# A change to a kernel

A Trainium2 kernel in raw Bass. Each change is traced through the code before it is run; then its result is given, and at the end why.

## The inputs

From the reference program:

~~~python
D_MODEL = 1024
BATCH = 1
SEQ = 512
DEPTH = 2
CHUNK = 64
EPS = 1e-6
ATT_HEAD_DIM = 64
ATT_Q_HEADS = 8
ATT_KV_HEADS = 2
ATT_GROUP = ATT_Q_HEADS // ATT_KV_HEADS
WINDOW = 128
SGU_BLOCK = 128
SGU_GROUPS = 8
SGU_GROUP_DIM = 64
SGU_WIDTH = SGU_GROUPS * SGU_GROUP_DIM
Q_W = ATT_Q_HEADS * ATT_HEAD_DIM
KV_W = ATT_KV_HEADS * ATT_HEAD_DIM
IN_W = Q_W + 2 * KV_W + 2 * SGU_WIDTH
MIX_W = Q_W + SGU_WIDTH
D_FF = 4 * D_MODEL
kernel_name = "hybrid_swa_sink_alibi_gmlp_block"
_drawn_inputs = setup_inputs
def setup_inputs(seed: int = 0) -> dict:
    key = jax.random.key(seed)
    ks = jax.random.split(key, 12)
    f32 = jnp.float32
    x = jax.random.normal(ks[0], (BATCH, SEQ, D_MODEL), f32)
    norm_mix = 1.0 + 0.05 * jax.random.normal(ks[1], (DEPTH, D_MODEL), f32)
    w_in = jax.random.normal(ks[2], (DEPTH, D_MODEL, IN_W), f32) * D_MODEL ** -0.5
    sinks = 0.5 * jax.random.normal(ks[3], (DEPTH, ATT_Q_HEADS), f32)
    w_s = jax.random.normal(ks[4], (DEPTH, SGU_GROUPS, SGU_BLOCK, SGU_BLOCK), f32) * SGU_BLOCK ** -0.5
    b_s = 1.0 + 0.1 * jax.random.normal(ks[5], (DEPTH, SGU_GROUPS, SGU_BLOCK), f32)
    w_o = jax.random.normal(ks[6], (DEPTH, MIX_W, D_MODEL), f32) * MIX_W ** -0.5
    norm_ffn = 1.0 + 0.05 * jax.random.normal(ks[7], (DEPTH, D_MODEL), f32)
    w_up = jax.random.normal(ks[8], (DEPTH, D_MODEL, D_FF), f32) * D_MODEL ** -0.5
    w_down = jax.random.normal(ks[9], (DEPTH, D_FF, D_MODEL), f32) * D_FF ** -0.5
    norm_final = 1.0 + 0.05 * jax.random.normal(ks[10], (D_MODEL,), f32)
    return {"x": x, "norm_mix": norm_mix, "w_in": w_in, "sinks": sinks,
            "w_s": w_s, "b_s": b_s, "w_o": w_o, "norm_ffn": norm_ffn,
            "w_up": w_up, "w_down": w_down, "norm_final": norm_final}
def setup_inputs(seed=0):
    import zlib
    import numpy as np
    out = dict(_drawn_inputs(seed))
    spreads = {}
    factors = {'sinks': 6.901}
    for name, (base, spread) in spreads.items():
        noise = np.random.default_rng([zlib.crc32(name.encode()), seed]).standard_normal(out[name].shape)
        drawn = base * np.exp(spread * noise) if base else spread * noise
        out[name] = __import__('jax').numpy.asarray(drawn.astype(out[name].dtype))
    for name, factor in factors.items():
        out[name] = (out[name] * factor).astype(out[name].dtype)
    return out
~~~

## The kernel

This version passes the check below. Parts that the changes do not touch are left out, as marked.

~~~python
from contextlib import ExitStack
import concourse.bass as bass
from concourse import mybir
F32 = mybir.dt.float32
F32R = mybir.dt.float32r
ALU = mybir.AluOpType
ACT = mybir.ActivationFunctionType
AX = mybir.AxisListType
P = 128
DEPTH = 2
SEQ = 512
D = 1024
KC = D // P
CHUNK = 64
NCH = SEQ // CHUNK
HD = 64
HQ = 8
NT = SEQ // P
GROUPS = 8
FF = 4 * D
QUARTERS = FF // D
# ... lines 22 to 25 left out
HALF = SEQ // 2
A12, A11, A22, F1, F7, F2, F5, F6, A21 = range(9)
FACTORS = 7
M3, M4, M2, M1, M6, M5, M7 = range(7)
PRODUCTS = ((A11, 0, ((0, 0, 1), (1, 0, 1))), (A22, 1, ((0, 1, 1), (1, 1, 1))), (F2, 2, ((1, 1, 1), (1, 0, -1))),
            (F1, 0, ((0, 1, 1), (1, 0, 1))), (F6, 1, ((1, 0, 1),)), (F5, 2, ((0, 0, 1), (0, 1, -1))),
            (F7, 0, ((0, 1, 1),)))
READ_BEFORE = {M1: M3, M6: M4, M5: M2, M7: M1}
# ... lines 34 to 87 stand in the diff
    return True
LOWS_BY_DVE = [0]
# ... lines 90 to 128 stand in the diff
            return ctx.enter_context(nc.sbuf_tensor(name, shape, dt))
        def sem(name):
            return ctx.enter_context(nc.semaphore(name))
        whi = sb("whi", [P, SLOTS, D], F32R)
        wlo = sb("wlo", [P, SLOTS, D], F32R)
# ... lines 134 to 156 stand in the diff
        xlo = sb("xlo", [P, KC, SEQ], F32R)
# ... lines 158 to 178 left out
        sspart = sb("sspart", [P, 2])
# ... lines 180 to 186 stand in the diff
        const_landed = sem("const_landed")
# ... lines 188 to 195 left out
        w_used = sem("w_used")
# ... lines 197 to 202 left out
        xlo_ready = sem("xlo_ready")
        tile_done = sem("tile_done")
        x_added = sem("x_added")
# ... lines 206 to 217 left out
        vband_taken = sem("vband_taken")
# ... lines 219 to 226 stand in the diff
        gelu_ready = sem("gelu_ready")
# ... lines 228 to 233 left out
        vn_ready = sem("vn_ready")
# ... lines 235 to 242 stand in the diff
        weights_summed = sem("weights_summed")
# ... lines 244 to 251 left out
        def bank(l, i):
            return banks[i ^ 4 if l % 2 else i]
        def mixbuf(pr):
            return (vt if pr % 2 else kt)[:, CHUNK:]
# ... lines 256 to 258 left out
            return hid[:, 4 * (i % 2):4 * (i % 2) + 4, :].rearrange("p f k -> p (f k)")
# ... lines 260 to 266 stand in the diff
            if low_by_vector(n):
                engine.wait_ge(low_by_dve, LOWS_BY_DVE[n + 1])
            else:
                engine.wait_ge(low_by_pool, n + 1 - LOWS_BY_DVE[n + 1])
        block = ctx.enter_context(nc.Block())
        @block.sync
        def _(sp):
            def load(row, slot):
                sp.dma_start(raw_at(slot), weights[row]).then_inc(raw_landed[slot], 16)
            def load_mix(l, pos):
                if pos >= 4:
                    wait_low(sp, nth(l, pos - 4))
                elif l:
                    wait_low(sp, nth(l - 1, down_pos(QUARTERS - 1, M7 if pos < 2 else M6, pos % 2)))
                load(l * LAYER_ROWS + pos, mix_slot(pos))
            def load_up(l, q, i):
# ... lines 283 to 302 stand in the diff
                if n:
                    sp.wait_ge(xn_ready, n * NT)
                sp.dma_start(gbc[:, :], gains[n:n + 1, :].broadcast_to([P, D])).then_inc(gain_landed, 16)
            def load_gate(l):
                lo, hi = slice(0, CHUNK), slice(CHUNK, P)
# ... lines 308 to 316 left out
            sp.dma_start(bias[:, :, :].rearrange("p c k -> p (c k)"), alibi).then_inc(const_landed, 16)
            for r in range(2):
# ... lines 319 to 330 stand in the diff
                    for r in (M2, M5, M3, M4, M6, M7):
# ... lines 332 to 346 left out
        def _(pool):
            pool.memset(eps[:, 0:1], EPS)
            pool.memset(eps[:, 1:2], 4 * EPS).then_inc(eps_set, 1)
            def low(n):
                pool.wait_ge(whi_ready, n + 1)
# ... lines 352 to 364 stand in the diff
                    for r in (M3, M4, M6, M7):
# ... lines 366 to 368 left out
        def _(pe):
            def three(o, hi, lo, n, wc, tokens, first, last, weights_move):
                s = n % SLOTS
                if weights_move:
                    pe.matmul(o, hi[:, tokens], wlo[:, s, wc], start=first, stop=False)
                    pe.matmul(o, hi[:, tokens], whi[:, s, wc], start=False, stop=False)
                    return pe.matmul(o, lo[:, tokens], whi[:, s, wc], start=False, stop=last)
                pe.matmul(o, wlo[:, s, wc], hi[:, tokens], start=first, stop=False)
                pe.matmul(o, whi[:, s, wc], hi[:, tokens], start=False, stop=False)
                return pe.matmul(o, whi[:, s, wc], lo[:, tokens], start=False, stop=last)
# ... lines 379 to 386 left out
            def turn(norm, i):
                l = norm // 2
                pe.wait_ge(xn_ready, norm * NT + i + 1)
                if i >= 2:
                    pe.wait_ge(xlo_ready, norm * 8 + (i - 2) * 2 + 2)
                for b in range(2):
                    for c in range(4):
                        mm = pe.transpose(turn_bank(l, i, b)[:, tok(c)], xn(i)[:, tok(4 * b + c)], ident[:, :])
                    mm.then_inc(turned, 1)
            def gate_values(l, s4, places):
                n = nth(l, GV_POS + s4)
                wait_low(pe, n)
                for i in places:
# ... lines 400 to 404 left out
                    for b in range(2):
                        mm = three(bank(l, 4 + i)[:, :], xhi[:, 2 * s4 + b, :], xlo[:, 2 * s4 + b, :], n,
                                   slice(b * 512, (b + 1) * 512), tokens, s4 == 0 and b == 0, s4 == 3 and b == 1, True)
                    if i == NT - 1:
# ... lines 409 to 459 stand in the diff
                            product_banks(l, q, r, k)
                        mm = product_step(l, q, r, j, k)
                        if k == 0 and j == PAIRS - 1:
                            mm.then_inc(tile_done, 1)
                    if j % 2:
                        mm.then_inc(w_used, 1)
            def last_products(l, q, after):
                for k in range(2):
# ... lines 468 to 473 stand in the diff
                            if k == 0 and j == PAIRS - 1:
                                mm.then_inc(tile_done, 1)
                            if k == 1 and j % 2:
                                mm.then_inc(w_used, 1)
                        after(2 * k + r - M5)
# ... lines 479 to 524 left out
            def mix_positions(l, pr):
                pe.wait_ge(pt_taken, l * 8 + (pr + 1))
                for t in range(NT):
                    for r in range(2):
                        g = 2 * pr + r
                        mm = pe.matmul(sgu_bank(l, pr)[r * HD:(r + 1) * HD, tok(t)],
                                       gv[:, t, g * HD:(g + 1) * HD], wst[:, g, :], start=True, stop=True)
# ... lines 532 to 538 stand in the diff
                            mm = pe.matmul(bank(l, 4 + b)[part, (n % 2) * 256:(n % 2 + 1) * 256],
                                           vband[:, n, part], band[:, 2 * half:2 * half + 2, n, :],
                                           start=True, stop=True)
# ... lines 542 to 550 stand in the diff
                return columns(bank(l, up_bank(q, i)), nth(l, up_pos(q, i)), xhi, xlo, tokens)
# ... lines 552 to 558 left out
            for l in range(DEPTH):
# ... lines 560 to 601 left out
                def turn_others(kc):
                    if kc == 2:
                        turn_probs(l, 2)
                    if kc == 5:
# ... lines 606 to 621 stand in the diff
                up(l, 0, 2, early)
                for m in range(3):
                    up(l, 0, m, late).then_inc(w_used, 1)
# ... lines 625 to 635 left out
        def _(act):
# ... lines 637 to 646 stand in the diff
                    elif r in (M2, M5):
                        act.wait_ge(raw_landed[slot], 16 * block_loads(l, q, r, g))
# ... lines 649 to 652 left out
                if n >= SLOTS:
                    act.wait_ge(w_used, n - SLOTS + 1)
                act.activation(whi[:, n % SLOTS, :], raw_at(slot), ACT.Copy).then_inc(whi_ready, 1)
            def squares(norm, i):
# ... lines 657 to 668 stand in the diff
                act.activation(rt[:, c:c + 1], ss[:, c:c + 1], ACT.Sqrt, scale=1.0 / D, bias=eps[:, 0:1]) \
                    .then_inc(root_ready, 1)
            def turned_high(norm, i):
                l, t = norm // 2, order(norm)[i]
                for b in range(2):
                    act.wait_ge(turned, norm * 8 + i * 2 + b + 1)
                    act.copy(xhi[:, 4 * b:4 * b + 4, tok(t)],
                             turn_bank(l, i, b)[:, :].rearrange("p (c k) -> p c k", c=4)).then_inc(xhi_ready, 1)
# ... lines 677 to 693 left out
            for l in range(DEPTH):
                def hi(pos):
                    high(nth(l, pos))
# ... lines 697 to 725 left out
                def take_values():
                    for nh in range(2):
                        act.wait_ge(vband_filled, l * 2 + (nh + 1))
                        act.copy(vband[:, 4 * nh:4 * nh + 4, :],
                                 bank(l, 4 + nh)[:, :].rearrange("p (n k) -> p n k", n=4)).then_inc(vband_taken, 1)
                def take_turned(ci):
                    c = C_ORDER[ci]
                    for f in range(2 * ci, 2 * ci + 2):
# ... lines 734 to 746 stand in the diff
                gelu_square(2)
# ... lines 748 to 781 left out
# ... lines 782 to 816 stand in the diff
                    high(first)
# ... lines 818 to 823 left out
                    squares(norm, 3)
# ... lines 825 to 831 stand in the diff
                    act.activation(z[:, i % 2, :], bank(l, up_bank(q, i))[:, :], ACT.Relu).then_inc(relu_ready, 1)
# ... lines 833 to 838 left out
                def a11_high(q, j):
                    act.wait_ge(hid_ready, (l * QUARTERS + q) * KC + 2 * j + 1)
                    act.copy(fhi[:, 0, j, :], hid[:, A11, :]).then_inc(hid_hi, 1)
# ... lines 842 to 876 left out
        def _(dve):
# ... lines 878 to 883 left out
            def normed(norm, i):
                t, c = order(norm)[i], norm * NT + i
                close(norm, i)
                if i >= 2:
                    dve.wait_ge(turned, norm * 8 + (i - 2) * 2 + 2)
                dve.scalar_tensor_tensor(xn(i), xt[:, t, :], rr[:, c:c + 1], gbc[:, :], ALU.mult, ALU.mult) \
                    .then_inc(xn_ready, 1)
            def turned_low(norm, i):
                l, t = norm // 2, order(norm)[i]
                for b in range(2):
                    dve.wait_ge(xhi_ready, norm * 8 + i * 2 + b + 1)
                    dve.tensor_tensor(xlo[:, 4 * b:4 * b + 4, tok(t)],
                                      turn_bank(l, i, b)[:, :].rearrange("p (c k) -> p c k", c=4),
                                      xhi[:, 4 * b:4 * b + 4, tok(t)], ALU.subtract).then_inc(xlo_ready, 1)
            def low(n):
                dve.wait_ge(whi_ready, n + 1)
                dve.tensor_tensor(wlo[:, n % SLOTS, :], raw_at(raw_slot(n)), whi[:, n % SLOTS, :], ALU.subtract) \
                    .then_inc(low_by_dve, 1)
# ... lines 902 to 914 left out
            for l in range(DEPTH):
# ... lines 916 to 987 left out
                def mixed(pr):
                    dve.wait_ge(sgu_filled, l * 4 + (pr + 1))
                    if pr >= 2:
                        dve.wait_ge(sgu_ready, l * 4 + (pr - 1))
                    dve.tensor_tensor(mixbuf(pr).rearrange("p (t i) -> p t i", t=NT),
                                      sgu_bank(l, pr)[:, :].rearrange("p (t i) -> p t i", t=NT),
                                      bsb[:, pr:pr + 1, :].broadcast_to([P, NT, P]), ALU.add).then_inc(sgu_taken, 1)
# ... lines 995 to 1014 stand in the diff
                dve.memset(kt[:, 0:CHUNK], 0.0)
                dve.memset(vt[:, 0:CHUNK], 0.0).then_inc(pads_set, 1)
# ... lines 1017 to 1054 left out
                product(0)
# ... lines 1056 to 1089 stand in the diff
                    dve.tensor_tensor(flo[:, 0, j, :], hid[:, A11, :], fhi[:, 0, j, :], ALU.subtract).then_inc(hid_lo, 1)
                def factors(q, j):
                    dve.wait_ge(hid_ready, (l * QUARTERS + q) * KC + 2 * j + 2)
# ... lines 1093 to 1105 left out
                def low_down(q, r, g):
# ... lines 1107 to 1114 stand in the diff
                        dve.wait_ge(tile_done, tiled_down(l, q, r))
                    else:
                        dve.wait_ge(w_used, nth(l, down_pos(q, r, 1)) + 1)
# ... lines 1118 to 1127 left out
                def add_both(q, r):
# ... lines 1129 to 1133 left out
                    for row, col, sign in PRODUCTS[r][2]:
                        wait_block(q, r, 1, row, col)
                        block = xt[:, 2 * row:2 * row + 2, col * 512:(col + 1) * 512]
# ... lines 1137 to 1142 stand in the diff
                    factors(q, 0)
# ... lines 1144 to 1175 left out
                    if q < QUARTERS - 1:
# ... lines 1177 to 1180 left out
                        low_up(q + 1, 2)
# ... lines 1182 to 1202 stand in the diff
                dve.scalar_tensor_tensor(xt[:, t, :], xt[:, t, :], rr[:, c:c + 1], gbc[:, :], ALU.mult, ALU.mult) \
# ... lines 1204 to 1218 left out
def kernel(**inputs):
# ... lines 1220 to 1223 left out
    L = DEPTH
    qw, kvw, sw = HQ * HD, 2 * HD, GROUPS * HD
# ... lines 1226 to 1229 left out
    at = [qw, qw + kvw, qw + 2 * kvw, qw + 2 * kvw + sw, qw + 2 * kvw + 2 * sw]
    k_cols, v_cols, u_cols, gv_cols = (w_in[:, :, s:e] for s, e in zip(at, at[1:]))
# ... lines 1232 to 1242 stand in the diff
    mlp = np.concatenate([up, down], axis=2).reshape(L, -1, P, D)
    stream = np.concatenate([gv_part, tiles(k_cols), tiles(q_cols), tiles(v_cols), tiles(u_cols), wo, mlp],
                            axis=1).reshape(L * LAYER_ROWS, P, D)
# ... lines 1246 to 1271 left out
~~~

## The check

Each version is built for the chip and then run in the instruction-level simulator with its race detector on. The run must end, and the outputs must be finite and agree with the reference within bounds. A version can fail by a data race, a semaphore race, a deadlock, NaN or inf, wrong values, a read of memory that it has not written, or a refusal by the build. The simulator fills memory that was never written with NaN and refuses most reads of bytes that still belong to an earlier tile.

## Change 1, to the kernel above

~~~diff
--- before.py
+++ after.py
@@ -34,54 +34,69 @@
 PAIRS = KC // 2
 UP_ORDER = (0, 4, 1, 5, 2, 6, 3, 7)
 UP_BANKS = ((2, 3, 0, 1), (1, 3, 0, 2))
-GV_POS, K_POS, Q_POS, V_POS, U_POS, WO_POS, MLP_POS = 0, 4, 5, 9, 10, 14, 22
+GV_POS, K_POS, Q_POS, V_POS, U_POS, WO_POS, MLP_POS = 0, 4, 5, 9, 10, 14, 28
 PER_QUARTER = KC + 2 * len(PRODUCTS)
 PER_LAYER = MLP_POS + QUARTERS * PER_QUARTER
 SLOTS = 5
 WARM = 6
 REWARM = 2
-RAW_SLOTS = 8
+RAW_SLOTS = 10
 B11, B12, B21, B22 = range(4)
 PRODUCT_SLOT = (0, 2, 4, 4, 0, 6, 2)
+WO_SLOT = (0, 2, 0, 0, 8, 2, 0)
 PRODUCT_BLOCKS = ((B11, B21), (B22, B12), (B12,), None, (B11, B12), (B21,), (B22, B21))
-MIX_LOADS = (5, 5, 6, 6, 0, 0, 0, 0)
-QUARTER_LOADS = (4, 4, 4, 4, 1, 1, 1, 1)
+MIX_LOADS = (6, 6, 6, 6, 0, 0, 0, 0, 1, 1)
+QUARTER_LOADS = (4, 4, 4, 4, 1, 1, 1, 1, 0, 0)
+WO_LOADS = {0: 4, 1: 5, 2: 5, 4: 1, 5: 6, 6: 6}
+WO_ADDS = (2, 2, 1, 1, 0, 0, 0, 0, 1, 1)
 QUARTER_ADDS = 2
 QUARTER_ROWS = 2 * KC
-LAYER_ROWS = MLP_POS + QUARTERS * QUARTER_ROWS
-MIX_PAIRS = ((4, 5), (6, 0), (1, 2), (3, 7))
+MLP_ROW = WO_POS + KC
+LAYER_ROWS = MLP_ROW + QUARTERS * QUARTER_ROWS
+WO_PAIRS = (1, 0, 2, 3, 1, 2, 3)
+WO_READ_BEFORE = {M6: M3, M5: M2, M7: M1}
 C_ORDER = (0, 2, 1, 3)
+ATTEND_ORDER = (2, 3, 0, 1)
 NORMS = 2 * DEPTH + 1
 def nth(l, pos):
     return l * PER_LAYER + pos
 def up_pos(q, i):
     return MLP_POS + q * PER_QUARTER + i
 def down_pos(q, r, g):
-    return MLP_POS + q * PER_QUARTER + KC + 2 * r + g
-def wo_pos(h, g):
-    return WO_POS + h * 4 + g
+    return (MLP_POS + q * PER_QUARTER + KC if q >= 0 else WO_POS) + 2 * r + g
+def product_slot(q, r):
+    return PRODUCT_SLOT[r] if q >= 0 else WO_SLOT[r]
 def loads(l, slot):
     return l * (MIX_LOADS[slot] + QUARTERS * QUARTER_LOADS[slot])
 def mix_slot(pos):
     return (pos + 2) % 4
 def block_loads(l, q, r, g):
-    slot = PRODUCT_SLOT[r] + g
+    slot = product_slot(q, r) + g
+    if q < 0:
+        return loads(l, slot) + WO_LOADS[r]
     late = 4 if r in (M6, M7) else 3 if r in (M3, M4) else 1
     return loads(l, slot) + MIX_LOADS[slot] + q * QUARTER_LOADS[slot] + late
 def block_adds(l, q, r):
-    return (l * QUARTERS + q) * QUARTER_ADDS + (2 if r in (M6, M7) else 1)
+    slot = product_slot(q, r)
+    before = l * (WO_ADDS[slot] + (QUARTERS * QUARTER_ADDS if slot < 4 else 0))
+    if q < 0:
+        return before + (2 if r == M7 else 1)
+    return before + WO_ADDS[slot] + q * QUARTER_ADDS + (2 if r in (M6, M7) else 1)
 def up_loads(l, q, i):
     return loads(l, i % 4) + MIX_LOADS[i % 4] + q * QUARTER_LOADS[i % 4] + i // 4 + 1
 def raw_slot(n):
     l, pos = divmod(n, PER_LAYER)
+    if pos < WO_POS:
+        return mix_slot(pos)
     if pos < MLP_POS:
-        return mix_slot(pos)
+        return WO_SLOT[(pos - WO_POS) // 2] + pos % 2
     i = (pos - MLP_POS) % PER_QUARTER
     return i % 4 if i < KC else PRODUCT_SLOT[(i - KC) // 2] + i % 2
+WO_LOW_BY_VECTOR = (down_pos(-1, M2, 1), down_pos(-1, M1, 0), down_pos(-1, M1, 1), down_pos(-1, M5, 0), down_pos(-1, M7, 0))
 def low_by_vector(n):
     l, pos = divmod(n, PER_LAYER)
     if pos < MLP_POS:
-        return n < 2
+        return n < 2 or pos in WO_LOW_BY_VECTOR
     q, i = divmod(pos - MLP_POS, PER_QUARTER)
     if i < KC:
         return q > 0 or i > 4
@@ -90,39 +105,37 @@
 for _n in range(DEPTH * PER_LAYER):
     LOWS_BY_DVE.append(LOWS_BY_DVE[-1] + low_by_vector(_n))
 def block_row(l, q, b, g):
-    return l * LAYER_ROWS + MLP_POS + q * QUARTER_ROWS + KC + 2 * b + g
+    return l * LAYER_ROWS + (MLP_ROW + q * QUARTER_ROWS + KC if q >= 0 else WO_POS) + 2 * b + g
 def summed_weights(l, q, g):
-    return (l * QUARTERS + q) * 2 + g + 1
+    return (l * (QUARTERS + 1) + q + 1) * 2 + g + 1
 def order(norm):
-    return (2, 3, 0, 1) if norm and norm % 2 == 0 else (0, 1, 2, 3)
+    return (2, 3, 0, 1) if norm else (0, 1, 2, 3)
 def adds_of(r):
     return len(PRODUCTS[r][2])
 ADDS_DOWN = 2 * sum(adds_of(r) for r in range(len(PRODUCTS)))
-ADDS = 2 * NT + QUARTERS * ADDS_DOWN
-TILED = 2 * (NT - 1) + QUARTERS * len(PRODUCTS)
-def added(l, h, t):
-    return l * ADDS + h * NT + t + 1
+ADDS = (QUARTERS + 1) * ADDS_DOWN
+TILED = (QUARTERS + 1) * len(PRODUCTS)
+def last_of_stage(q):
+    return q in (-1, QUARTERS - 1)
 def added_down(l, q, r, k):
     i = 2 * sum(adds_of(p) for p in range(r)) + (k + 1) * adds_of(r)
-    if q == QUARTERS - 1 and r == M5:
+    if last_of_stage(q) and r == M5:
         i += k * adds_of(M7)
-    elif q == QUARTERS - 1 and r == M7:
+    elif last_of_stage(q) and r == M7:
         i -= (1 - k) * adds_of(M5)
-    return l * ADDS + 2 * NT + q * ADDS_DOWN + i
+    return l * ADDS + (q + 1) * ADDS_DOWN + i
 def by_tiles(q, r):
-    return q == QUARTERS - 1 and r in (M6, M5, M7)
+    return last_of_stage(q) and r in (M6, M5, M7)
 def added_block(l, q, r, k, i):
     if by_tiles(q, r):
         return added_down(l, q, r, k) - adds_of(r) + i + 1
     return added_down(l, q, r, 1) - 2 * adds_of(r) + 2 * (i + 1)
-def tiled(l, h, t):
-    return l * TILED + h * (NT - 1) + t + 1
 def tiled_down(l, q, r):
-    return l * TILED + 2 * (NT - 1) + q * len(PRODUCTS) + r + 1
+    return l * TILED + (q + 1) * len(PRODUCTS) + r + 1
 def up_bank(q, i):
     return 2 * UP_BANKS[q % 2][i // 2] + i % 2
 def down_bank(q, r, k):
-    return 2 * UP_BANKS[q % 2][PRODUCTS[r][1]] + k
+    return 2 * (UP_BANKS[q % 2][PRODUCTS[r][1]] if q >= 0 else WO_PAIRS[r]) + k
 def build(nc, x, gains, weights, sinks, ws, bs, alibi, ident_in, out):
     with ExitStack() as ctx:
         def sb(name, shape, dt=F32):
@@ -134,23 +147,26 @@
         with ExitStack() as mixer:
             def sbm(name, shape, dt=F32):
                 return mixer.enter_context(nc.sbuf_tensor(name, shape, dt))
-            ahi = sbm("ahi", [P, KC, SEQ], F32R)
-            alo = sbm("alo", [P, KC, SEQ], F32R)
             qt = sbm("qt", [P, NCH, 4, CHUNK])
-            vband = sbm("vband", [P, NCH, P])
-            band = sbm("band", [P, 4, NCH, P])
+            gv = sbm("gv", [P, NT, SEQ])
             ut = sbm("ut", [P, 4, SEQ])
-            gv = sbm("gv", [P, NT, SEQ])
             pp = sbm("pp", [P, 2, SEQ])
             sq = sbm("sq", [P, 2, SEQ])
-            kt = sbm("kt", [P, CHUNK + SEQ])
-            vt = sbm("vt", [P, CHUNK + SEQ])
+            sbm("rest_1", [P, D])
+            band = sbm("band", [P, 4, NCH, P])
+            vband = sbm("vband", [P, NCH, P])
+            mixed_at = sbm("mixed_at", [P, 4, PAIRS, HALF])
+            differ = sbm("differ", [P, 2, PAIRS, HALF])
+            with ExitStack() as gating:
+                kt = gating.enter_context(nc.sbuf_tensor("kt", [P, CHUNK + SEQ], F32))
+                vt = gating.enter_context(nc.sbuf_tensor("vt", [P, CHUNK + SEQ], F32))
+            rawm = sbm("rawm", [P, 2, D])
         fhi = sb("fhi", [P, FACTORS, PAIRS, HALF], F32R)
         flo = sb("flo", [P, FACTORS, PAIRS, HALF], F32R)
         hid = sb("hid", [P, A21 + 1, HALF])
         z = sb("z", [P, 2, SEQ])
-        rawx = sb("rawx", [P, RAW_SLOTS - 4, D])
-        sb("rest", [P, 896])
+        rawx = sb("rawx", [P, 4, D])
+        sb("rest_2", [P, 768])
         raw = sb("raw", [P, 4, D])
         xt = sb("xt", [P, NT, D])
         xhi = sb("xhi", [P, KC, SEQ], F32R)
@@ -180,7 +196,7 @@
         bank_pairs = [ctx.enter_context(nc.psum_tensor(f"bank_pair{i}", [P, 2, 512], F32)) for i in range(4)]
         banks = [bank_pairs[i // 2][:, i % 2, :] for i in range(8)]
         raw_landed = [sem(f"raw_landed{s}") for s in range(RAW_SLOTS)]
-        sum_landed = [sem(f"sum_landed{s}") for s in range(4)]
+        sum_landed = {s: sem(f"sum_landed{s}") for s in (0, 1, 2, 3, 8, 9)}
         x_landed = [sem(f"x_landed{t}") for t in range(NT)]
         gain_landed = sem("gain_landed")
         ident_landed = sem("ident_landed")
@@ -219,8 +235,14 @@
         pt_filled = sem("pt_filled")
         pt_taken = sem("pt_taken")
         pv_filled = sem("pv_filled")
-        att_hi = sem("att_hi")
-        att_lo = sem("att_lo")
+        att_copied = sem("att_copied")
+        a11_hi = sem("a11_hi")
+        a11_lo = sem("a11_lo")
+        a22_hi = sem("a22_hi")
+        a22_lo = sem("a22_lo")
+        differ_ready = sem("differ_ready")
+        differ_hi = sem("differ_hi")
+        differ_lo = sem("differ_lo")
         square_ready = sem("square_ready")
         poly_ready = sem("poly_ready")
         tanh_ready = sem("tanh_ready")
@@ -235,8 +257,6 @@
         sgu_filled = sem("sgu_filled")
         sgu_taken = sem("sgu_taken")
         sgu_ready = sem("sgu_ready")
-        sgu_hi = sem("sgu_hi")
-        sgu_lo = sem("sgu_lo")
         relu_ready = sem("relu_ready")
         hid_ready = sem("hid_ready")
         factors_ready = sem("factors_ready")
@@ -260,7 +280,7 @@
         def turn_bank(l, i, b):
             return bank(l, 2 * (i % 2) + b)
         def raw_at(slot):
-            return raw[:, slot, :] if slot < 4 else rawx[:, slot - 4, :]
+            return raw[:, slot, :] if slot < 4 else rawx[:, slot - 4, :] if slot < 8 else rawm[:, slot - 8, :]
         def tok(t):
             return slice(t * P, (t + 1) * P)
         def wait_low(engine, n):
@@ -283,20 +303,26 @@
                 if i >= 4:
                     wait_low(sp, nth(l, up_pos(q, i - 4)))
                 elif q == 0:
-                    wait_low(sp, nth(l, MLP_POS - 4 + i))
+                    wait_low(sp, nth(l, down_pos(-1, M7 if i < 2 else M5, i % 2)))
                 else:
                     wait_low(sp, nth(l, down_pos(q - 1, M6 if i < 2 else M7, i % 2)))
-                load(l * LAYER_ROWS + MLP_POS + q * QUARTER_ROWS + i, i % 4)
+                load(l * LAYER_ROWS + MLP_ROW + q * QUARTER_ROWS + i, i % 4)
             def load_block(l, q, r, g):
-                if r in (M3, M4):
+                if q < 0 and r in (M3, M4):
+                    wait_low(sp, nth(l, WO_POS - 4 + WO_SLOT[r] + g))
+                elif q < 0 and r == M6:
+                    sp.wait_ge(sgu_ready, l * 4 + 4)
+                elif q < 0:
+                    wait_low(sp, nth(l, down_pos(q, {M2: M3, M5: M4, M7: M1}[r], g)))
+                elif r in (M3, M4):
                     wait_low(sp, nth(l, up_pos(q, 4 + PRODUCT_SLOT[r] + g)))
                 elif r in (M6, M7):
                     wait_low(sp, nth(l, down_pos(q, M3 if r == M6 else M4, g)))
                 elif q == 0:
-                    sp.wait_ge(w_used, nth(l, wo_pos(1, 3)) + 1)
+                    sp.wait_ge(w_used, nth(l, down_pos(-1, M7, 1)) + 1)
                 else:
                     wait_low(sp, nth(l, down_pos(q - 1, M1 if r == M2 else M5, g)))
-                load(block_row(l, q, PRODUCT_BLOCKS[r][0], g), PRODUCT_SLOT[r] + g)
+                load(block_row(l, q, PRODUCT_BLOCKS[r][0], g), product_slot(q, r) + g)
             def load_x(t):
                 sp.dma_start(xt[:, t, :], x[t]).then_inc(x_landed[t], 16)
             def load_gain(n):
@@ -319,12 +345,15 @@
                 src = sinks[:, r].rearrange("(a l) c -> a (l c)", a=1).broadcast_to([HD, DEPTH * 4])
                 sp.dma_start(sink[r * HD:(r + 1) * HD, :], src).then_inc(const_landed, 16)
             for l in range(DEPTH):
-                for pos in range(4 if l == 0 else 0, MLP_POS):
+                for pos in range(4 if l == 0 else 0, WO_POS):
                     load_mix(l, pos)
                     if pos == K_POS:
                         load_gate(l)
                     if pos == U_POS:
                         load_gain(2 * l + 1)
+                for r in (M3, M4, M2, M5, M6, M7):
+                    for g in range(2):
+                        load_block(l, -1, r, g)
                 for q in range(QUARTERS):
                     for i in range(KC):
                         load_up(l, q, i)
@@ -352,13 +381,30 @@
                 pool.tensor_tensor(wlo[:, n % SLOTS, :], raw_at(raw_slot(n)), whi[:, n % SLOTS, :], ALU.subtract) \
                     .then_inc(low_by_pool, 1)
             def add_block(l, q, r, g):
-                slot = PRODUCT_SLOT[r] + g
+                slot = product_slot(q, r) + g
                 pool.wait_ge(raw_landed[slot], 16 * block_loads(l, q, r, g))
                 pool.dma_start(raw_at(slot), weights[block_row(l, q, PRODUCT_BLOCKS[r][1], g)], accum_op=ALU.add) \
                     .then_inc(sum_landed[slot], 16)
             for l in range(DEPTH):
-                for pos in range(2 if l == 0 else 0, MLP_POS):
+                for pos in range(2 if l == 0 else 0, WO_POS - 1):
                     low(nth(l, pos))
+                for g in range(2):
+                    add_block(l, -1, M3, g)
+                low(nth(l, WO_POS - 1))
+                for g in range(2):
+                    add_block(l, -1, M4, g)
+                for r in (M3, M4):
+                    for g in range(2):
+                        low(nth(l, down_pos(-1, r, g)))
+                low(nth(l, down_pos(-1, M2, 0)))
+                for r in (M6, M7):
+                    for g in range(2):
+                        add_block(l, -1, r, g)
+                    if r == M6:
+                        for g in range(2):
+                            low(nth(l, down_pos(-1, M6, g)))
+                low(nth(l, down_pos(-1, M5, 1)))
+                low(nth(l, down_pos(-1, M7, 1)))
                 for q in range(QUARTERS):
                     for i in range(5 if q == 0 else 0):
                         low(nth(l, up_pos(q, i)))
@@ -409,51 +455,37 @@
                         mm.then_inc(w_used, 1)
                     elif s4 == 3:
                         mm.then_inc(gv_done, 1)
-            def mixed_half(l, before_chunk):
-                for g in range(4):
-                    n = nth(l, wo_pos(0, g))
-                    wait_low(pe, n)
-                    for t in range(NT):
-                        for b in range(2):
-                            kc = MIX_PAIRS[g][b]
-                            if t == 0:
-                                before_chunk(kc)
-                            mm = three(bank(l, t)[:, :], ahi[:, kc, :], alo[:, kc, :], n,
-                                       slice(b * 512, (b + 1) * 512), tok(t), g == 0 and b == 0, g == 3 and b == 1, True)
-                        if g == 3 and t < NT - 1:
-                            mm.then_inc(tile_done, 1)
-                    mm.then_inc(w_used, 1)
-            def mixed_tiles(l, after_tile):
-                for t in range(NT):
-                    for g in range(4):
-                        n = nth(l, wo_pos(1, g))
-                        if t == 0:
-                            wait_low(pe, n)
-                        for b in range(2):
-                            kc = MIX_PAIRS[g][b]
-                            mm = three(bank(l, 4 + t)[:, :], ahi[:, kc, :], alo[:, kc, :], n,
-                                       slice(b * 512, (b + 1) * 512), tok(t), g == 0 and b == 0, g == 3 and b == 1, True)
-                        if t == NT - 1:
-                            mm.then_inc(w_used, 1)
-                    if t < NT - 1:
-                        mm.then_inc(tile_done, 1)
-                    after_tile(t)
             def product_step(l, q, r, j, k):
                 f = PRODUCTS[r][0]
                 return three(bank(l, down_bank(q, r, k))[:, :], fhi[:, f - A11, j, :], flo[:, f - A11, j, :],
                              nth(l, down_pos(q, r, j // 2)), slice((j % 2) * 512, (j % 2 + 1) * 512), tok(k),
                              j == 0, j == PAIRS - 1, True)
             def product_banks(l, q, r, k):
-                if r in READ_BEFORE:
-                    p = READ_BEFORE[r]
+                if q < 0 and r == M3:
+                    pe.wait_ge(gelu_ready, l * 8 + 6)
+                elif q < 0 and r == M4:
+                    pe.wait_ge(gelu_ready, l * 8 + 8)
+                elif q < 0 and r in (M2, M1):
+                    pe.wait_ge(att_copied, l * 4 + 4)
+                elif r in (READ_BEFORE if q >= 0 else WO_READ_BEFORE):
+                    p = READ_BEFORE[r] if q >= 0 else WO_READ_BEFORE[r]
                     pe.wait_ge(x_added, added_block(l, q, p, k, adds_of(p) - 1))
                 else:
                     pe.wait_ge(relu_ready, (l * QUARTERS + q) * KC + 2 * PRODUCTS[r][1] + k + 1)
+            def mixed_factor(l, r, j):
+                if r == M3 and j in (0, PAIRS - 1):
+                    pe.wait_ge(a11_lo, l * 2 + (2 if j else 1))
+                elif r == M4 and j == 0:
+                    pe.wait_ge(a22_lo, l + 1)
+                elif r > M4 and j == 0:
+                    pe.wait_ge(differ_lo, l * 5 + r - M4)
             def product(l, q, r):
                 for j in range(PAIRS):
                     if j % 2 == 0:
                         wait_low(pe, nth(l, down_pos(q, r, j // 2)))
-                    if r in (M3, M4):
+                    if q < 0:
+                        mixed_factor(l, r, j)
+                    elif r in (M3, M4):
                         pe.wait_ge(hid_lo, ((l * QUARTERS + q) * PAIRS + j) * 2 + (2 if r == M4 else 1))
                     for k in range(2):
                         if j == 0:
@@ -468,6 +500,8 @@
                     for r in (M5, M7):
                         product_banks(l, q, r, k)
                         for j in range(PAIRS):
+                            if k == 0 and q < 0:
+                                mixed_factor(l, r, j)
                             if k == 0 and j % 2 == 0:
                                 wait_low(pe, nth(l, down_pos(q, r, j // 2)))
                             mm = product_step(l, q, r, j, k)
@@ -532,7 +566,7 @@
                 mm.then_inc(sgu_filled, 1)
             def attend(l):
                 pe.wait_ge(pt_taken, l * 8 + 8)
-                for b in range(4):
+                for b in ATTEND_ORDER:
                     for n in range(2 * b, 2 * b + 2):
                         for half in range(2):
                             part = slice(half * HD, (half + 1) * HD)
@@ -542,9 +576,9 @@
                     mm.then_inc(pv_filled, 1)
             def up(l, q, i, tokens=slice(0, SEQ)):
                 if q == 0:
-                    pe.wait_ge(xlo_ready, (2 * l + 1) * 8 + tokens.stop // P * 2)
-                    if tokens.start == 0 and i < 4:
-                        pe.wait_ge(x_added, added(l, 1, i))
+                    pe.wait_ge(xlo_ready, (2 * l + 1) * 8 + (4 if tokens.start else 8))
+                    if tokens.stop == SEQ and i < 4:
+                        pe.wait_ge(x_added, added_down(l, -1, M5 if i < 2 else M7, i % 2))
                 elif i >= 2:
                     p = (M6, M5, M7)[i // 2 - 1]
                     pe.wait_ge(x_added, added_block(l, q - 1, p, i % 2, adds_of(p) - 1))
@@ -606,16 +640,10 @@
                         turn_probs(l, 3)
                 project(l, U_POS + 3, turn_others)
                 attend(l)
-                def mixed(kc):
-                    if kc >= 4:
-                        pe.wait_ge(sgu_lo, l * 4 + (kc - 4 + 1))
-                    else:
-                        pe.wait_ge(att_lo, l * 4 + 4)
-                pe.wait_ge(gelu_ready, l * 8 + 8)
-                mixed_half(l, mixed)
-                pe.wait_ge(att_lo, l * 4 + 4)
-                mixed_tiles(l, lambda t: turn(2 * l + 1, t - 1) if t else None)
-                early, late = slice(0, HALF), slice(HALF, SEQ)
+                for r in (M3, M4, M2, M1, M6):
+                    product(l, -1, r)
+                last_products(l, -1, lambda i: turn(2 * l + 1, i - 1) if i else None)
+                late, early = slice(0, HALF), slice(HALF, SEQ)
                 up(l, 0, 0, early)
                 up(l, 0, 1, early)
                 turn(2 * l + 1, 3)
@@ -637,10 +665,10 @@
             def high(n):
                 l, pos = divmod(n, PER_LAYER)
                 slot = raw_slot(n)
-                if pos < MLP_POS:
+                if pos < WO_POS:
                     act.wait_ge(raw_landed[slot], 16 * (loads(l, slot) + pos // 4 + 1))
                 else:
-                    q, i = divmod(pos - MLP_POS, PER_QUARTER)
+                    q, i = divmod(pos - MLP_POS, PER_QUARTER) if pos >= MLP_POS else (-1, pos - WO_POS + KC)
                     r, g = divmod(i - KC, 2)
                     if i < KC:
                         act.wait_ge(raw_landed[slot], 16 * up_loads(l, q, i))
@@ -657,12 +685,9 @@
                 l, t, c = norm // 2, order(norm)[i], norm * NT + i
                 if norm == 0:
                     act.wait_ge(x_landed[t], 16)
-                elif norm % 2:
-                    act.wait_ge(x_added, added(l, 1, i))
-                elif i < 2:
-                    act.wait_ge(x_added, added_down(l - 1, QUARTERS - 1, M6, i))
                 else:
-                    act.wait_ge(x_added, added_down(l - 1, QUARTERS - 1, M7, i - 2))
+                    at, q = (l, -1) if norm % 2 else (l - 1, QUARTERS - 1)
+                    act.wait_ge(x_added, added_down(at, q, M6, i) if i < 2 else added_down(at, q, M7, i - 2))
                 act.activation(z[:, :, :].rearrange("p a k -> p (a k)"), xt[:, t, :], ACT.Square,
                                accum_out=ss[:, c:c + 1]).then_inc(summed, 1)
                 act.wait_ge(summed, c + 1)
@@ -734,13 +759,21 @@
                         act.wait_ge(pt_filled, l * 8 + (f + 1))
                         act.copy(band[:, c, 4 * (f % 2):4 * (f % 2) + 4, :],
                                  bank(l, 4 + (f + 2) % 4)[:, :].rearrange("p (n k) -> p n k", n=4)).then_inc(pt_taken, 1)
-                def product_high(pr):
-                    act.wait_ge(sgu_ready, l * 4 + (pr + 1))
-                    act.copy(ahi[:, 4 + pr, :], sq[:, pr % 2, :]).then_inc(sgu_hi, 1)
-                def attended_high(b):
-                    act.wait_ge(pv_filled, l * 4 + (b + 1))
-                    act.copy(ahi[:, 0:4, tok(b)].rearrange("p t (n q) -> p t n q", n=2),
-                             bank(l, 4 + b)[:, :].rearrange("p (n t q) -> p t n q", n=2, t=4)).then_inc(att_hi, 1)
+                def a11_high(part):
+                    chunks = slice(0, 3) if part == 0 else slice(3, 4)
+                    act.wait_ge(sgu_ready, l * 4 + chunks.stop)
+                    act.copy(fhi[:, 0, chunks, :], mixed_at[:, 0, chunks, :]).then_inc(a11_hi, 1)
+                def attended(i):
+                    b = ATTEND_ORDER[i]
+                    act.wait_ge(pv_filled, l * 4 + (i + 1))
+                    act.copy(mixed_at[:, 2 + b // 2, :, tok(b % 2)].rearrange("p t (n q) -> p t n q", n=2),
+                             bank(l, 4 + b)[:, :].rearrange("p (n t q) -> p t n q", n=2, t=4)).then_inc(att_copied, 1)
+                def a22_high():
+                    act.wait_ge(att_copied, l * 4 + 2)
+                    act.copy(fhi[:, 1, :, :], mixed_at[:, 3, :, :]).then_inc(a22_hi, 1)
+                def difference_high(r):
+                    act.wait_ge(differ_ready, l * 5 + r - M4)
+                    act.copy(fhi[:, PRODUCTS[r][0] - A11, :, :], differ[:, r % 2, :, :]).then_inc(differ_hi, 1)
                 gelu_square(0)
                 gelu_square(1)
                 tanh(0)
@@ -782,35 +815,33 @@
                 hi(17)
                 gelu_square(6)
                 tanh(6)
-                product_high(0)
-                product_high(1)
                 take_turned(2)
                 take_turned(3)
-                product_high(2)
+                a11_high(0)
                 gelu_square(7)
-                attended_high(0)
+                attended(0)
                 tanh(7)
-                attended_high(1)
-                attended_high(2)
-                attended_high(3)
-                product_high(3)
-                hi(18)
+                attended(1)
+                a22_high()
+                attended(2)
+                attended(3)
+                a11_high(1)
+                hi(down_pos(-1, M2, 0))
                 act.activation(root[:, :], eps[:, 0:1], ACT.Sqrt)
-                for g in range(1, 4):
-                    hi(wo_pos(1, g))
-                def close_mixer(norm, first):
-                    for t in range(NT):
-                        if t:
-                            turned_high(norm, t - 1)
-                        squares(norm, t)
-                        if t == 1:
-                            high(first)
-                        if t == 2:
-                            high(first + 1)
-                            high(first + 2)
-                    high(first + 3)
-                    turned_high(norm, NT - 1)
-                    high(first + 4)
+                difference_high(M2)
+                hi(down_pos(-1, M2, 1))
+                difference_high(M1)
+                hi(down_pos(-1, M1, 0))
+                hi(down_pos(-1, M1, 1))
+                difference_high(M6)
+                hi(down_pos(-1, M6, 0))
+                difference_high(M5)
+                hi(down_pos(-1, M6, 1))
+                difference_high(M7)
+                hi(down_pos(-1, M5, 0))
+                hi(down_pos(-1, M5, 1))
+                hi(down_pos(-1, M7, 0))
+                hi(down_pos(-1, M7, 1))
                 def close_layer(norm, first):
                     squares(norm, 0)
                     squares(norm, 1)
@@ -825,7 +856,7 @@
                     high(first + 3)
                     turned_high(norm, 3)
                     high(first + 4)
-                close_mixer(2 * l + 1, nth(l, up_pos(0, 0)))
+                close_layer(2 * l + 1, nth(l, up_pos(0, 0)))
                 def hidden(q, i):
                     c = (l * QUARTERS + q) * KC + i
                     act.wait_ge(w_used, nth(l, up_pos(q, i)) + 1)
@@ -995,20 +1026,29 @@
                 def product(pr):
                     dve.wait_ge(gelu_ready, l * 8 + (4 + pr + 1))
                     dve.wait_ge(sgu_taken, l * 4 + (pr + 1))
-                    if pr >= 2:
-                        dve.wait_ge(sgu_lo, l * 4 + (pr - 1))
-                    dve.scalar_tensor_tensor(sq[:, pr % 2, :], mixbuf(pr), 0.5, ut[:, pr, :],
+                    by_block = lambda ap: ap.rearrange("p (b t) -> p b t", b=2)
+                    dve.scalar_tensor_tensor(mixed_at[:, 0:2, pr, :], by_block(mixbuf(pr)), 0.5, by_block(ut[:, pr, :]),
                                              ALU.mult, ALU.mult).then_inc(sgu_ready, 1)
-                def sgu_low(pr):
-                    dve.wait_ge(sgu_hi, l * 4 + (pr + 1))
-                    dve.tensor_tensor(alo[:, 4 + pr, :], sq[:, pr % 2, :], ahi[:, 4 + pr, :], ALU.subtract) \
-                        .then_inc(sgu_lo, 1)
-                def attended_low(b):
-                    dve.wait_ge(att_hi, l * 4 + (b + 1))
-                    dve.tensor_tensor(alo[:, 0:4, tok(b)].rearrange("p t (n q) -> p t n q", n=2),
-                                      bank(l, 4 + b)[:, :].rearrange("p (n t q) -> p t n q", n=2, t=4),
-                                      ahi[:, 0:4, tok(b)].rearrange("p t (n q) -> p t n q", n=2),
-                                      ALU.subtract).then_inc(att_lo, 1)
+                def a11_mixed_low(part):
+                    chunks = slice(0, 3) if part == 0 else slice(3, 4)
+                    dve.wait_ge(a11_hi, l * 2 + part + 1)
+                    dve.tensor_tensor(flo[:, 0, chunks, :], mixed_at[:, 0, chunks, :], fhi[:, 0, chunks, :],
+                                      ALU.subtract).then_inc(a11_lo, 1)
+                def a22_mixed_low():
+                    dve.wait_ge(a22_hi, l + 1)
+                    dve.tensor_tensor(flo[:, 1, :, :], mixed_at[:, 3, :, :], fhi[:, 1, :, :], ALU.subtract) \
+                        .then_inc(a22_lo, 1)
+                def difference(r):
+                    a11, a21, a12, a22 = (mixed_at[:, i, :, :] for i in range(4))
+                    one, other = {M2: (a21, a22), M1: (a11, a22), M6: (a21, a11), M5: (a12, a11), M7: (a12, a22)}[r]
+                    dve.wait_ge(att_copied, l * 4 + 4)
+                    dve.wait_ge(sgu_ready, l * 4 + 4)
+                    dve.tensor_tensor(differ[:, r % 2, :, :], one, other, ALU.subtract).then_inc(differ_ready, 1)
+                def difference_low(r):
+                    f = PRODUCTS[r][0] - A11
+                    dve.wait_ge(differ_hi, l * 5 + r - M4)
+                    dve.tensor_tensor(flo[:, f, :, :], differ[:, r % 2, :, :], fhi[:, f, :, :], ALU.subtract) \
+                        .then_inc(differ_lo, 1)
                 def gate_tile(i):
                     gate(i, gv[:, order(2 * l)[i], :])
                 poly(0)
@@ -1056,34 +1096,13 @@
                 product(1)
                 mixed(2)
                 mixed(3)
-                sgu_low(0)
-                sgu_low(1)
                 product(2)
-                sgu_low(2)
+                a11_mixed_low(0)
                 poly(7)
-                attended_low(0)
                 gate(7, ut[:, 3, :])
                 product(3)
-                attended_low(1)
-                attended_low(2)
-                attended_low(3)
-                sgu_low(3)
-                def add(h, t):
-                    if t < NT - 1:
-                        dve.wait_ge(tile_done, tiled(l, h, t))
-                    else:
-                        dve.wait_ge(w_used, nth(l, wo_pos(h, 3)) + 1)
-                    cols = slice(h * 512, (h + 1) * 512)
-                    dve.tensor_tensor(xt[:, t, cols], bank(l, 4 * h + t)[:, :], xt[:, t, cols], ALU.add) \
-                        .then_inc(x_added, 1)
-                for t in range(NT):
-                    add(0, t)
-                for t in range(NT):
-                    add(1, t)
-                    if t:
-                        turned_low(2 * l + 1, t - 1)
-                    normed(2 * l + 1, t)
-                turned_low(2 * l + 1, NT - 1)
+                a11_mixed_low(1)
+                a22_mixed_low()
                 def a11_low(q, j):
                     c = (l * QUARTERS + q) * PAIRS + j
                     dve.wait_ge(hid_hi, 2 * c + 1)
@@ -1107,8 +1126,8 @@
                     low(nth(l, down_pos(q, r, g)))
                 def sum_m1(q, g):
                     wait_low(dve, nth(l, down_pos(q, M2, g)))
-                    dve.wait_ge(raw_landed[PRODUCT_SLOT[M5] + g], 16 * block_loads(l, q, M5, g))
-                    b12, b21 = raw_at(PRODUCT_SLOT[M1] + g), raw_at(PRODUCT_SLOT[M5] + g)
+                    dve.wait_ge(raw_landed[product_slot(q, M5) + g], 16 * block_loads(l, q, M5, g))
+                    b12, b21 = raw_at(product_slot(q, M1) + g), raw_at(product_slot(q, M5) + g)
                     dve.tensor_tensor(b12, b12, b21, ALU.subtract).then_inc(weights_summed, 1)
                 def add_product(q, r, k):
                     if k == 0:
@@ -1137,6 +1156,42 @@
                         pair = bank_pairs[(down_bank(q, r, 0) ^ 4 if l % 2 else down_bank(q, r, 0)) // 2]
                         dve.tensor_tensor(block, block, pair[:, :, :], ALU.add if sign > 0 else ALU.subtract) \
                             .then_inc(x_added, 2)
+                def close_stage(q, norm):
+                    normed(norm, 0)
+                    normed(norm, 1)
+                    add_product(q, M5, 0)
+                    turned_low(norm, 0)
+                    add_product(q, M7, 0)
+                    normed(norm, 2)
+                    add_product(q, M5, 1)
+                    turned_low(norm, 1)
+                    add_product(q, M7, 1)
+                    turned_low(norm, 2)
+                    normed(norm, 3)
+                    turned_low(norm, 3)
+                difference(M2)
+                difference(M1)
+                low_down(-1, M2, 1)
+                difference_low(M2)
+                sum_m1(-1, 0)
+                sum_m1(-1, 1)
+                difference_low(M1)
+                low_down(-1, M1, 0)
+                difference(M6)
+                low_down(-1, M1, 1)
+                add_both(-1, M3)
+                difference_low(M6)
+                difference(M5)
+                add_both(-1, M4)
+                difference_low(M5)
+                difference(M7)
+                add_both(-1, M2)
+                low_down(-1, M5, 0)
+                difference_low(M7)
+                add_both(-1, M1)
+                low_down(-1, M7, 0)
+                add_both(-1, M6)
+                close_stage(-1, 2 * l + 1)
                 for q in range(QUARTERS):
                     a11_low(q, 0)
                     low_up(q, 5)
@@ -1182,21 +1237,11 @@
                         low_up(q + 1, 3)
                         add_both(q, M7)
                         low_up(q + 1, 4)
-                norm, last = 2 * l + 2, QUARTERS - 1
+                last = QUARTERS - 1
                 add_both(last, M6)
                 if l < DEPTH - 1:
-                    normed(norm, 0)
-                    normed(norm, 1)
-                    add_product(last, M5, 0)
-                    turned_low(norm, 0)
-                    add_product(last, M7, 0)
-                    normed(norm, 2)
-                    add_product(last, M5, 1)
-                    turned_low(norm, 1)
-                    add_product(last, M7, 1)
-                    turned_low(norm, 2)
-                    normed(norm, 3)
-                    turned_low(norm, 3)
+                    close_stage(last, 2 * l + 2)
+            norm = NORMS - 1
             def scaled(i):
                 close(norm, i)
                 t, c = order(norm)[i], norm * NT + i
@@ -1232,11 +1277,8 @@
     gv_part = rows(gv_cols).reshape(L, 4, 2, P, sw).transpose(0, 1, 3, 2, 4).reshape(L, 4, P, D)
     w_o = a["w_o"]
     att_rows = w_o[:, :qw].reshape(L, 2, 4, HD, D).transpose(0, 2, 1, 3, 4).reshape(L, qw, D)
-    wo = np.concatenate([att_rows, w_o[:, qw:]], axis=1).reshape(L, KC, P, 2, 512)
-    by_half = lambda w, pairs: np.stack(
-        [np.stack([np.concatenate([w[:, i, :, h], w[:, j, :, h]], axis=-1) for i, j in pairs], axis=1)
-         for h in range(2)], axis=1).reshape(L, 8, P, D)
-    wo = by_half(wo, MIX_PAIRS)
+    wo = np.concatenate([w_o[:, qw:], att_rows], axis=1).reshape(L, 2, 2, 2, P, 2, 512)
+    wo = wo.transpose(0, 1, 5, 2, 4, 3, 6).reshape(L, 8, P, D)
     up = tiles(a["w_up"]).reshape(L, QUARTERS, KC, P, D)[:, :, list(UP_ORDER)]
     down = a["w_down"].reshape(L, QUARTERS, 2, 2, 2, P, 2, 512)
     down = down.transpose(0, 1, 2, 6, 3, 5, 4, 7).reshape(L, QUARTERS, 8, P, D)
~~~

### Trace

1. The diff, hunk by hunk.
 - Constants: `MLP_POS` 28, `RAW_SLOTS` 10, `WO_SLOT`, new load and add counts, `WO_PAIRS`, `ATTEND_ORDER`, row and slot helpers.
 - Counters: `block_row`, `order`, `added_down` and `tiled_down` take q = -1.
 - SBUF: `ahi`/`alo` go; `mixed_at`, `differ`, `rest_1`, `rawm` come; `kt`/`vt` sit in an inner stack under `rawm`.
 - Semaphores: `sum_landed` for six slots; `att_*` and `sgu_hi/lo` replaced by a11, a22 and differ counters.
 - SP and Pool: the w_o blocks are loaded and summed as products.
 - PE: `mixed_half`/`mixed_tiles` become seven products; `attend` and `up` are reordered.
 - ACT and DVE: A11, A22 and difference factors, `close_stage`.
 - Host: w_o is rearranged into blocks.

2. Space and overlays. Mixer bytes per partition: qt 0-8192, gv -16384, ut -24576, pp -28672, sq -32768, rest_1 -36864, band -53248, vband -57344, mixed_at -73728, differ -81920, then kt/vt 81920-86528 under rawm 81920-90112. After release: fhi 0-28672, flo -57344, hid -66560, z -70656, rawx -87040, rest_2 -90112. Both ends are 90112; before they were 90624. Space closes, and raw still starts beyond all overlays.

3. Load counts. Mix positions 0..13 use `(pos + 2) % 4`: slots 0 and 1 get 3 loads, slots 2 and 3 get 4. Slot 0 then takes M3 (4th), M2 (5th), M7 (6th); slot 2 takes M4 (5th), M5 (6th); slot 8 takes M6 once. `MIX_LOADS` and `WO_LOADS` give those numbers. Additions: slots 0/1 two (M3, M7), slots 2/3 one, slots 8/9 one, as `WO_ADDS`. M7's count is 2, the others 1. Closed.

4. Can SP, Pool, ACT and DVE wait in a ring? M3 loads wait for lows 10 and 11, and M4 for 12 and 13. Pool makes lows to 12, issues the M3 sums, makes low 13, then issues the M4 sums. M2 waits for M3's lows, M5 for M4's, M6 for `sgu_ready`, M7 for M1's lows on DVE. Pool reaches M7's sums after M6's lows, and ACT's high of M6 precedes any high of M7. ACT's high at 21 (M1,1) needs `w_used` 17, thus M4's first use; at 27 it needs 23, M6's first half. PE gives both without later data. The four M5/M7 weights held across `k` fit in five slots. Closed.

5. rawm over kt/vt. `product(3)` is the last reader through `mixbuf`, and M6's load has `sp.wait_ge(sgu_ready, l * 4 + 4)`. The q=0 M2/M5 loads over differ and rawm wait for `w_used` at M7,1, after `differ_lo` and the M6 weights. PE's M7 needed the last difference low, so DVE has finished with differ. Closed.

6. mixed_at over hid and z. `squares` of norm 2l+1 overwrites z and `normed` overwrites hid. Both follow the first add of `add_both(-1, M6)`, which DVE issues after `difference(M7)` and `difference_low(M7)`. ACT's own copies finished, since `differ_ready` needed `att_copied` 4 and `a11_lo`/`a22_lo` precede the differences. Closed.

7. fhi over qt, gv, ut, pp. `a11_high(0)` writes qt after `take_turned(3)`, whose eighth `pt_filled` follows every score on PE. F2 and F5 fall on ut and F1 and F7 on gv; all wait on `differ_ready`, itself behind `sgu_ready` 4, which consumed the gating matmuls and ut. F6 falls on pp, also after `gate(7)`. Closed.

8. flo over sq, rest_1, band, vband. A22 low lands in `rest_1`, free while PE still reads band. The difference lows land in band and vband, after `att_copied` 4. The A11 low is the delicate one: part 0 writes 28672-31744, all of `sq[:, 0, :]` and half of `sq[:, 1, :]`, while ACT goes on with `gelu_square(7)` and DVE with `poly(7)`. Does GELU tile 7 still use sq? The bodies of `gelu_square`, `poly` and `tanh` are left out. The old `product` wrote `sq[:, pr % 2, :]` with waits only for `gelu_ready`, `sgu_taken` and `sgu_lo`, and the new layout leaves pp, not sq, under the late F6. That suits an sq dead by then, but it also suits a `gelu_square(7)` writing half 1 after old `product_high(2)`. The printed lines show no conflict and cannot exclude one. Part 1 follows `gate(7)` and is safe either way.

9. differ rotation. Slots r % 2: M2 0, M1 1, M6 0, M5 1, M7 0. `difference(M6)` follows `difference_low(M2)`, which waited for `differ_hi`, and then DVE's `whi_ready` wait in `low_down(-1, M1, 0)`, whose high waited for the later `sum_m1`; before M5 and M7 DVE waits for a `differ_hi` whose `differ_ready` came after the last low of the same slot. `l * 5 + r - M4` counts 1..5 in program order on ACT and DVE. Closed.

10. PSUM. M3 uses banks 2/3, M4 0/1, M2 4/5, M1 6/7, M6 2/3, M5 4/5, M7 6/7. M2 and M1 wait for all four `att_copied`; M6, M5 and M7 wait for `x_added` of M3, M2 and M1. M3 needs only `gelu_ready` 6, yet `mixed_factor` at j=0 already needs `a11_lo`. Whether GELU tiles 4 and 5 hold banks 2/3 rests on left-out lines, but `gelu_ready` 8 guards the other pair. `turn` writes banks 0-3 after `xn_ready`, behind the M4 and M6 adds. `up` i=0,1 writes banks 4/5 after M5's adds, i=2,3 banks 6/7 after M7's. A collision as the Trainium skill's PSUM page describes is not seen.

11. `attend` starts with bank 6. It waits for `pt_taken` 8, so every transpose bank is emptied. `attended(0)` and `attended(1)` copy b=2 and 3 into `mixed_at[:, 3]`, which is what `a22_high` reads after `att_copied` 2. Closed.

12. Token order. `order(1)` is now (2, 3, 0, 1); `early` is 256-512 and needs `xlo_ready` 4, `late` needs 8. The turned tiles match, and `early` carries the bank wait since its stop is SEQ. Closed.

13. Host. w_o's gate rows come first, so row half 0 pairs with `mixed_at[:, 0:2]` and half 1 with attention. The transpose gives column half, then pairs of chunks, as `block_row` with b = 2*row + column and `j // 2`, `j % 2` read. Semaphore growth is about eight. Closed.

14. Weighing. Counts, ring waits, overlays and banks close. The riskiest new access is `a11_mixed_low(0)` over sq; its ordering after `a11_hi` is printed, while the last use of sq is not. The forecast is a pass; should it fail, a data race there is the first candidate.

Verdict before the run: it passes the check (chance of passing: 62 in 100).

### Result

The version passed the check. It also gave the right result on a Trainium2 chip.

## Why change 1 passed

A near version deadlocked:

~~~text
DeadlockException: Deadlock detected!
simulate(): machine quiescent with 21 timeline(s) still parked — deadlock:
  Core 0: PL waits for SP, SP waits for PL.
  Core 0: PL is stuck at I-539 (DMACopy, kernel.py:386): raw_landed3 (Sem103) is 64 and must be >= 80. SP
~~~

From that version to this one:

~~~diff
--- before.py
+++ after.py
@@ -387,10 +387,11 @@
                     .then_inc(sum_landed[slot], 16)
             for l in range(DEPTH):
-                for pos in range(2 if l == 0 else 0, U_POS + 2):
+                for pos in range(2 if l == 0 else 0, WO_POS - 1):
                     low(nth(l, pos))
-                for r in (M3, M4):
-                    for g in range(2):
-                        add_block(l, -1, r, g)
-                    low(nth(l, U_POS + 2 + r - M3))
+                for g in range(2):
+                    add_block(l, -1, M3, g)
+                low(nth(l, WO_POS - 1))
+                for g in range(2):
+                    add_block(l, -1, M4, g)
                 for r in (M3, M4):
                     for g in range(2):
~~~

The near version broke in the Pool queue, which makes the low parts that SP waits for and also issues the accumulating DMAs that wait for SP's loads. `load_block` for M4, g=1 first waits for the low of `WO_POS - 4 + WO_SLOT[r] + g` = 14 - 4 + 2 + 1 = 13, because position 13 sits in slot 3. That low is Pool's: 13 is not in `WO_LOW_BY_VECTOR`.

In the passing version `low(nth(l, WO_POS - 1))`, which is position 13, stands before the M4 `add_block` pair. Positions 10 and 11, which M3's loads need, come in the loop before it, as does 12, needed by M4, g=0. So each M3 and M4 sum waits only on a load whose slot-freeing low Pool has already issued.

The near version issues lows to 11, the M3 sums, low 12, both M4 sums, then low 13. The M4, g=1 sum waits for 16 * 5 = 80. Slot 3 has had positions 1, 5, 9 and 13, so it stands at 4 * 16 = 64: the message's `raw_landed3 (Sem103) is 64 and must be >= 80`. SP's load waits for low 13, queued behind the sum: `PL waits for SP, SP waits for PL`.

The rule comes from the code and the message: where an in-order queue makes the low that frees a slot, it must issue that low before it waits for that slot's next load.

The trace in hindsight. The forecast was right. Step 4 decided it: it placed low 13 ahead of the M4 sums and matched it to the loads' waits. Step 3's counts, recomputed, agree: four mix loads in slot 3, and M5 its sixth.

No step's conclusion proved false. Step 1 has one slip: it lists `order` among the helpers that take q = -1, but `order` takes `norm`, as step 12 reads it.

Step 8 left open whether GELU tile 7 still uses sq when `a11_mixed_low(0)` writes it, and step 10 whether GELU tiles 4 and 5 hold banks 2/3; both rest on left-out bodies. The race detector's clean run shows no unordered conflict at either place for this version in the simulator. The chip run shows a right result only. Step 14 ranked the sq access as riskiest; the near run shows that the Pool order was a real risk too.

To carry over. When staging loads gain accumulating DMAs on the queue that also makes the low parts, check for each sum that the low freeing its slot, where that queue makes it, is issued earlier on that queue.
